# A change to a kernel

A Trainium2 kernel in Tile for eight cores. Each change is traced through the code before it is run; then its result is given, and at the end why.

## The inputs

From the reference program:

~~~python
D_MODEL = 2048
BATCH = 1
SEQ = 256
DEPTH = 1
CHUNK = 64
GLA_HEADS = 4
GLA_DK = D_MODEL // 2 // GLA_HEADS
GLA_DV = D_MODEL // GLA_HEADS
GLA_RANK = 16
GLA_TAU = 16.0
GMLP_BLOCK = 128
GMLP_GROUPS = 4
GMLP_DG = D_MODEL // GMLP_GROUPS
D_FF = ((8 * D_MODEL + 3 * 256 - 1) // (3 * 256)) * 256
PLE_DIM = 256
ALPHA = (2 * DEPTH) ** 0.25
BETA = (8 * DEPTH) ** -0.25
LN_EPS = 1e-5
SPLIT_SIZES = (
    GLA_HEADS * GLA_DK,
    GLA_HEADS * GLA_DK,
    GLA_HEADS * GLA_DV,
    GLA_HEADS * GLA_DV,
    GLA_HEADS * GLA_RANK,
    D_MODEL,
    D_MODEL,
    D_MODEL,
    D_MODEL,
)
D_IN = sum(SPLIT_SIZES)
kernel_name = "hybrid_gla_gmlp_deepnorm_block"
_first_inputs = setup_float32
_narrow_inputs = setup_float32
~~~

The reference program's inputs, by name, type and shape, before any split over the cores:

~~~text
x: bfloat16 [1, 256, 2048]
p: bfloat16 [1, 1, 256, 256]
ln0_g: bfloat16 [2048]
ln0_b: bfloat16 [2048]
w_in: bfloat16 [1, 2048, 14400]
b_in: bfloat16 [1, 14400]
w_f2: bfloat16 [1, 4, 16, 256]
b_f2: bfloat16 [1, 4, 256]
gla_norm_g: bfloat16 [1, 4, 512]
gmlp_ln_g: bfloat16 [1, 4, 512]
gmlp_ln_b: bfloat16 [1, 4, 512]
w_s: bfloat16 [1, 4, 128, 128]
b_s: bfloat16 [1, 4, 128]
w_o: bfloat16 [1, 2048, 2048]
ln1_g: bfloat16 [1, 2048]
ln1_b: bfloat16 [1, 2048]
w_gu: bfloat16 [1, 2048, 11264]
w_down: bfloat16 [1, 5632, 2048]
w_pg: bfloat16 [1, 2048, 2048]
b_pg: bfloat16 [1, 2048]
w_pu: bfloat16 [1, 256, 2048]
ln2_g: bfloat16 [1, 2048]
ln2_b: bfloat16 [1, 2048]
~~~

## The kernel

This version passes the check below.

~~~python
import numpy as np
from concourse import mybir
import concourse.bass as bass
from concourse import replica_groups as rg
ALL = [list(range(8))]
BF = mybir.dt.bfloat16
F32 = mybir.dt.float32
I32 = mybir.dt.int32
AF = mybir.ActivationFunctionType
OP = mybir.AluOpType
PE_Q, SP_Q, DVE_Q, POOL_Q = (mybir.EngineType.PE, mybir.EngineType.SP, mybir.EngineType.DVE,
                            mybir.EngineType.Pool)
ALPHA = 2.0 ** 0.25
EPS = 1e-5
C8 = ("core_a", "core_b", "hbm")
C4 = ("core_a", "core_b")
def input_shard_spec():
    return {
        "w_f2": (None, C4, None, "hbm"),
        "b_f2": (None, C4, "hbm"),
        "gla_norm_g": (None, C4, "hbm"),
        "gmlp_ln_g": (None, C4, "hbm"),
        "gmlp_ln_b": (None, C4, "hbm"),
        "w_s": (None, C4, None, None),
        "b_s": (None, C4, None),
        "w_o": (None, C8, None),
        "w_down": (None, C8, None),
        "w_pg": (None, None, C8),
        "b_pg": (None, C8),
        "w_pu": (None, None, C8),
    }
def _bf16(a):
    import ml_dtypes
    return np.asarray(a, dtype=ml_dtypes.bfloat16)
def kernel(tc, ins, outs):
    nc = tc.nc
    out = outs[0]
    V, A, G, T = nc.vector, nc.scalar, nc.gpsimd, nc.tensor
    eye = np.eye(128, dtype=np.float32)
    ii = np.arange(128)
    sel8 = (ii[:, None] // 8 == ii[None, :] // 8).astype(np.float32) / 2048.0
    eye_d = nc.inline_tensor(_bf16(eye), name="eye")
    sel_d = nc.inline_tensor(sel8.astype(np.float32), name="sel")
    dmas = []
    window = [1100 * 1024]
    hold = []
    def sync_after(i, j):
        tc.add_manual_dep(i.ins, j.ins.name,
                          mybir.DependencyInfo(mybir.DependencyClass.Sync, mybir.DependencyReason.DATA), reason="pace")
    def order_after(i, j):
        tc.add_manual_dep(i.ins, j.ins.name,
                          mybir.DependencyInfo(mybir.DependencyClass.NoSync, mybir.DependencyReason.SCHED_ONLY),
                          reason="order")
    smalls = []
    def wdma(out_ap, in_ap, small=1):
        i = nc.sync.dma_start(out=out_ap, in_=in_ap)
        if hold:
            j = hold.pop()
            if j is not None:
                sync_after(i, j)
        size = 2 * int(np.prod(out_ap.shape))
        for j, n in reversed(dmas):
            size += n
            if size > window[0]:
                sync_after(i, j)
                break
        dmas.append((i, 2 * int(np.prod(out_ap.shape))))
        for _ in range(min(small, len(smalls))):
            nc.sync.dma_start(out=smalls[0][0], in_=smalls[0][1])
            smalls.pop(0)
        return i
    def sdma(out_ap, in_ap):
        smalls.append((out_ap, in_ap))
    import contextlib
    with contextlib.ExitStack() as es:
        P = es.enter_context(tc.sbuf_pool(name="main", bufs=1))
        acc = es.enter_context(tc.psum_pool(name="acc", bufs=4))
        aux = es.enter_context(tc.psum_pool(name="aux", bufs=4))
        es.enter_context(tc.manual_schedule(engines={PE_Q, SP_Q, DVE_Q, POOL_Q}))
        def accT(shape, dt=F32, nm="acc"):
            return acc.tile(shape, dt, name=nm, tag="acc")
        def auxT(shape, dt=F32, nm="aux"):
            return aux.tile(shape, dt, name=nm, tag="aux")
        def sb(shape, dt, nm, tag=None):
            return P.tile(shape, dt, name=nm, tag=tag or nm)
        epsr = sb([128, 1], F32, "epsr")
        V.memset(epsr[:], EPS)
        pre = sb([128, 1], F32, "pre")
        A.activation(pre[:], epsr[:], AF.Sqrt)
        mhalf = sb([128, 2], F32, "mhalf")
        V.memset(mhalf[:], -0.5)
        ones = sb([128, 128], BF, "ones")
        V.memset(ones[:], 1.0)
        I_t = sb([128, 128], BF, "eye_s")
        SEL_t = sb([128, 128], F32, "sel_s")
        I_bf, SEL = I_t[:], SEL_t[:]
        GB = [sb([128, 2, 256], BF, "GB%d" % i) for i in range(3)]
        def gb_src(src):
            return src.rearrange("(n f) -> n f", f=256).unsqueeze(0).broadcast_to([16, 8, 256])
        xs = sb([128, 2, 256], BF, "xs")
        w_in = ins["w_in"][0]
        b_in = ins["b_in"]
        wv = sb([128, 16, 272], BF, "wv", "Swv")
        wpu = sb([128, 2, 256], BF, "wpu")
        pin = sb([128, 2, 256], BF, "pin")
        x_own = ins["x"][0].rearrange("(b q) d -> q b d", b=2)
        for arm in tc.SwitchCoreId([SP_Q], n=128):
            r = arm.logical % 8
            nc.sync.dma_start(out=xs[:], in_=x_own[r * 16:r * 16 + 16].rearrange("t b (n f) -> (t n) b f", f=256))
            nc.sync.dma_start(out=SEL_t[:], in_=sel_d[:, :])
            for q in range(2):
                if q == 1:
                    nc.sync.dma_start(out=GB[0][:, 0, :], in_=gb_src(ins["ln0_g"]))
                    nc.sync.dma_start(out=GB[0][:, 1, :], in_=gb_src(ins["ln0_b"]))
                    nc.sync.dma_start(out=I_t[:], in_=eye_d[:, :])
                    nc.sync.dma_start(out=pin[:], in_=ins["p"][0, 0].rearrange("(b p) n -> p b n", p=128))
                    nc.sync.dma_start(out=wpu[:], in_=ins["w_pu"][0].rearrange("(k p) n -> p k n", p=128))
                    nc.sync.dma_start(out=wv[:, :, 256:272], in_=w_in[:, (r // 2) * 16 + 6144:(r // 2) * 16 + 6160]
                                      .rearrange("(k p) n -> p k n", p=128))
                k0, k1 = (0, 8) if q == 0 else (8, 12)
                nc.sync.dma_start(out=wv[:, k0:k1, 0:256],
                                  in_=w_in[k0 * 128:k1 * 128, r * 256 + 2048:r * 256 + 2304]
                                  .rearrange("(k p) n -> p k n", p=128))
        pid = nc.sync.partition_id()
        MSK_t = sb([128, 128], BF, "msk_s")
        MSK = MSK_t[:]
        EYE_t = sb([128, 128], F32, "eyef_s")
        EYEF = EYE_t[:]
        G.memset(MSK, 1.0)
        G.memset(MSK_t[0:64, 64:128], 0.0)
        def wload(t, c0, base, ncol, step, n_dma=4, small=1):
            kk = 16 // n_dma
            for q in range(n_dma):
                wdma(t[:, q * kk:(q + 1) * kk, c0:c0 + ncol],
                     w_in[q * kk * 128:(q + 1) * kk * 128, bass.ds(pid * step + base, ncol)]
                     .rearrange("(k p) n -> p k n", p=128), small)
        def wcols(nm, base, ncol, step, n_dma=4):
            t = sb([128, 16, ncol], BF, nm, "S" + nm)
            wload(t, 0, base, ncol, step, n_dma)
            return t
        brow = sb([128, 528], BF, "brow")
        V.memset(brow[:], 0.0)
        bs = sb([128, 128], BF, "bs")
        V.memset(bs[:], 0.0)
        vA = sb([3, 128], BF, "vA")
        vB = sb([12, 128], BF, "vB")
        wf2 = sb([16, 128], BF, "wf2")
        ws = sb([128, 128], BF, "ws")
        sdma(brow[0:1, 0:256], b_in[:, bass.ds(pid * 256 + 2048, 256)])
        sdma(brow[0:1, 256:272], b_in[:, bass.ds((pid // 2) * 16 + 6144, 16)])
        for o_, i_ in smalls:
            nc.sync.dma_start(out=o_, in_=i_)
        smalls.clear()
        def rsqrt(v, n, nm):
            y = sb([128, n], F32, nm + "_y")
            G.tensor_tensor(y[:], v, mhalf[:, 0:n], op=OP.pow)
            return y
        def pair(dst, src, nm):
            with tc.collective(replica_groups=ALL, shared_outs=[dst], sems=1, alternate_barrier_sems=True,
                               stream=nm) as cc:
                (r,) = cc.sems
                for arm in tc.SwitchCoreId([mybir.EngineType.Pool], n=128):
                    pi = rg.get_cc_xor_peer_info(arm.logical, 1)
                    cc.remote_dma(dst, src, remote_sem=r, pid=pi.peer_pid, routing_id=pi.peer_routing_id,
                                  dma_engine_mask=pi.peer_dma_mask)
                    cc.wait_inc(r, bin(pi.peer_dma_mask).count("1"), acquire=[dst])
        def bcast(dst, src, stream=None, **kw):
            with tc.collective(replica_groups=ALL, shared_outs=[dst], sems=1, stream=stream) as cc:
                (r,) = cc.sems
                inc = cc.remote_dma_broadcast_einops(dst, src, remote_sem=r, **kw)
                cc.wait_inc(r, inc, acquire=[dst])
        def to_rank0(dst, src, stream):
            with tc.collective(replica_groups=ALL, shared_outs=[dst[:]], sems=1, stream=stream) as cc:
                (s,) = cc.sems
                for arm in tc.SwitchCoreId([mybir.EngineType.Pool], n=128):
                    r = arm.logical % 8
                    if r:
                        pi = rg.get_cc_xor_peer_info(arm.logical, r)
                        cc.remote_dma(dst[:, r, :], src[:], remote_sem=s, pid=pi.peer_pid,
                                      routing_id=pi.peer_routing_id, dma_engine_mask=pi.peer_dma_mask)
                    else:
                        n = sum(bin(rg.get_cc_xor_peer_info(arm.logical + q, q).peer_dma_mask).count("1")
                                for q in range(1, 8))
                        cc.wait_entry_barrier(synchronizes=[dst[:]])
                        cc.wait_inc(s, n, acquire=[dst[:]])
        onesf = sb([128, 256], F32, "onesf")
        V.memset(onesf[:], 1.0)
        seg = [0, 128, 256, 512]
        KT = sb([128, 768], BF, "KT")
        V.memset(KT[:], 0.0)
        fT = [sb([128, 6, 128], BF, "fT%d" % b) for b in range(2)]
        for b in range(2):
            V.memset(fT[b][64:128, 5, :], 0.0)
        warm_ps = auxT([128, 128], F32, "warm")
        def warm(n):
            for _ in range(n):
                T.matmul(warm_ps[:], lhsT=ones[:], rhs=ones[:], start=True, stop=True)
        hO = [sb([128, 256], BF, "hO%d" % b) for b in range(2)]
        hT = [sb([128, 8, 256], BF, "hT%d" % b) for b in range(2)]
        def to_feat(dst, y, between=None):
            pT = auxT([128, 2, 128], BF, "pT")
            for g2 in range(2):
                T.transpose(pT[:, g2, :], y[:, g2 * 128:(g2 + 1) * 128], I_bf)
            if between:
                between()
            return V.tensor_copy(dst.rearrange("p (t n g) -> p g t n", g=2, n=8),
                                 pT[:].rearrange("p g (t n) -> p g t n", n=8))
        pu = sb([128, 2, 256], BF, "pu")
        pTs = sb([128, 2, 256], BF, "pTs")
        def ple_t():
            pT_ = auxT([128, 2, 256], BF, "ppT")
            for kb in range(2):
                for b in range(2):
                    T.transpose(pT_[:, kb, b * 128:(b + 1) * 128], pin[:, b, kb * 128:(kb + 1) * 128], I_bf)
            order_after(A.activation(pre[:], epsr[:], AF.Softplus), A.copy(pTs[:], pT_[:]))
        def ple_up():
            pup = auxT([128, 2, 256], F32, "pup")
            for cb in range(2):
                for kb in range(2):
                    T.matmul(pup[:, cb, :], lhsT=wpu[:, kb, cb * 128:(cb + 1) * 128], rhs=pTs[:, kb, :],
                             start=kb == 0, stop=kb == 1)
            V.tensor_scalar(pu[:], pup[:], 0.5 / ALPHA, None, op0=OP.mult)
        warm(22)
        y0 = [None, None]
        ln0 = []
        for b in range(2):
            s1 = sb([128, 16], F32, "ln0s1%d" % b)
            s2 = sb([128, 16], F32, "ln0s2%d" % b)
            rr = V.reduce_sum(s1[:, 0:1], xs[:, b, :], axis=mybir.AxisListType.X)
            junk = sb([128, 256], BF, "j0%d" % b)
            A.activation(junk[:], xs[:, b, :], AF.Square, accum_out=s2[:, 0:1])
            ln0.append((s1, s2, rr))
        p20 = []
        for b in range(2):
            s1, s2, rr = ln0[b]
            p20.append(auxT([128, 2], F32, "p20"))
            T.matmul(p20[b][:, 0:1], lhsT=SEL, rhs=s1[:, 0:1], start=True, stop=True)
            T.matmul(p20[b][:, 1:2], lhsT=SEL, rhs=s2[:, 0:1], start=True, stop=True)
        warm(8)
        st0 = []
        for b in range(2):
            st0.append((sb([128, 2], F32, "me0%d" % b), sb([128, 1], F32, "nv0%d" % b),
                        sb([128, 1], F32, "sd0%d" % b), sb([128, 256], F32, "t0%d" % b),
                        sb([128, 256], BF, "y0%d" % b)))
        def ln0_stat(b):
            me0, nv0, sd0, t0, y = st0[b]
            V.tensor_copy(me0[:], p20[b][:])
            V.tensor_scalar(nv0[:], me0[:, 0:1], me0[:, 0:1], me0[:, 1:2], op0=OP.mult, op1=OP.subtract)
            return A.activation(sd0[:], nv0[:], AF.Sqrt, scale=-1.0, bias=epsr[:])
        def ln0_y(b):
            me0, nv0, sd0, t0, y = st0[b]
            V.scalar_tensor_tensor(t0[:], xs[:, b, :], me0[:, 0:1], GB[0][:, 0, :], op0=OP.subtract, op1=OP.mult)
            V.reciprocal(sd0[:], sd0[:])
            V.scalar_tensor_tensor(y[:], t0[:], sd0[:, 0:1], GB[0][:, 1, :], op0=OP.mult, op1=OP.add)
        ln0_stat(0)
        ln0_y(0)
        sq_last = ln0_stat(1)
        for b in range(2):
            if b:
                ln0_y(1)
            cp = to_feat(hO[b][:], st0[b][4])
            hold.insert(0, cp)
            bcast(hT[b][:], hO[b][:], stream="g%d" % b, repeat="R p f -> S p R f")
            if b == 0:
                ple_t()
                warm(12)
        ple_up()
        warm(4)
        V.tensor_copy(EYEF, I_bf)
        SEL8 = sb([128, 128], F32, "sel8")
        V.tensor_scalar(SEL8[:], SEL, 256.0, None, op0=OP.mult)
        gzln = sb([128, 2, 256], BF, "gzln")
        pid_a = nc.scalar.partition_id()
        def adma(out_ap, in_ap, after):
            order_after(nc.scalar.dma_start(out=out_ap, in_=in_ap), after)
        kq_base = lambda p: (p % 2) * 1024 + (p // 2) * 256
        adma(vA[0:2, :], b_in[0, bass.ds(kq_base(pid_a), 256)].rearrange("(k p) -> k p", p=128), sq_last)
        adma(vA[2:3, :], ins["b_f2"][0], sq_last)
        adma(wf2[:], ins["w_f2"][0, 0], sq_last)
        sdma(brow[0:1, 272:528], b_in[:, bass.ds(pid * 256 + 8256, 256)])
        wkq = sb([128, 16, 256], BF, "wkq")
        wdma(wv[:, 12:16, 0:256], w_in[1536:2048, bass.ds(pid * 256 + 2048, 256)].rearrange("(k p) n -> p k n", p=128),
             small=0)
        for k0, k1 in ((0, 4), (4, 8), (8, 12), (12, 16)):
            wdma(wkq[:, k0:k1, :], w_in[k0 * 128:k1 * 128, bass.ds(kq_base(pid), 256)].rearrange("(k p) n -> p k n", p=128))
        for i, base in enumerate((4096, 6208, 10304, 12352)):
            sdma(vB[2 * i:2 * i + 2, :], b_in[0, bass.ds(pid * 256 + base, 256)].rearrange("(k p) -> k p", p=128))
        wz = wcols("wz", 8256, 256, 256)
        sdma(vB[8:10, :], ins["gla_norm_g"][0, 0].rearrange("(k p) -> k p", p=128))
        sdma(vB[10:12, :], ins["b_pg"][0].rearrange("(k p) -> k p", p=128))
        sdma(ws[:], ins["w_s"][0, 0])
        sdma(bs[0:1, :], ins["b_s"][0])
        sdma(gzln[:, 0, :], ins["gmlp_ln_g"][0].broadcast_to([128, 256]))
        sdma(gzln[:, 1, :], ins["gmlp_ln_b"][0].broadcast_to([128, 256]))
        wog = wcols("wog", 4096, 256, 256)
        wu = wcols("wu", 6208, 256, 256)
        wga = wcols("wga", 10304, 256, 256)
        wgb = wcols("wgb", 12352, 256, 256)
        window[0] = 900 * 1024
        wo = sb([128, 2, 2048], BF, "wo")
        for cb in range(2):
            for q in range(2):
                wdma(wo[:, cb, q * 1024:(q + 1) * 1024],
                     ins["w_o"][0, cb * 128:(cb + 1) * 128, q * 1024:(q + 1) * 1024])
        for i, n in ((1, "ln1"), (2, "ln2")):
            sdma(GB[i][:, 0, :], gb_src(ins[n + "_g"][0]))
            sdma(GB[i][:, 1, :], gb_src(ins[n + "_b"][0]))
        w_gu = ins["w_gu"][0]
        wgu = sb([128, 16, 1408], BF, "wgu")
        for c0, src, ncol, nd in ((0, 0, 256, 4), (768, 5632, 256, 4), (256, 256, 448, 8), (1024, 5632 + 256, 384, 8),
                                  (704, 5632 + 640, 64, 2)):
            kk = 16 // nd
            for q in range(nd):
                wdma(wgu[:, q * kk:(q + 1) * kk, c0:c0 + ncol],
                     w_gu[q * kk * 128:(q + 1) * kk * 128, bass.ds(pid * 704 + src, ncol)]
                     .rearrange("(k p) n -> p k n", p=128))
        wpg = sb([128, 16, 256], BF, "wpg", "Swz")
        for q in range(4):
            wdma(wpg[:, q * 4:(q + 1) * 4, :],
                 ins["w_pg"][0, q * 512:(q + 1) * 512, :].rearrange("(k p) n -> p k n", p=128))
        wd = [sb([128, 2, 2048], BF, "wd%d" % i, t) for i, t in enumerate(("Swv", "Swog", "Swu"))]
        for g in range(4):
            for i in range(3):
                c = slice(g * 512, (g + 1) * 512)
                if i < 2:
                    wdma(wd[i][:, :, c], ins["w_down"][0, i * 256:(i + 1) * 256, c].rearrange("(k p) n -> p k n", p=128))
                else:
                    wdma(wd[i][:, 0, c], ins["w_down"][0, 512:640, c])
                    wdma(wd[i][0:64, 1, c], ins["w_down"][0, 640:704, c])
        def hk(t, k):
            return t[:].rearrange("p r f -> p (r f)")[:, k::16]
        hooks = []
        def featmm(ps, w, c0, b):
            for k in range(16):
                if k == 12 and hooks:
                    hooks.pop()()
                T.matmul(ps, lhsT=w[:, k, c0:c0 + 128], rhs=hk(hT[b], k), start=k == 0, stop=k == 15)
        def tokmm(ps, w, b0, b, c0=0, n=None):
            n = n or w.shape[2]
            for k in range(16):
                if k == 11 and hooks:
                    hooks.pop()()
                T.matmul(ps, lhsT=hk(hT[b], k), rhs=w[:, k, c0:c0 + n], start=k == 0, stop=False)
            T.matmul(ps, lhsT=ones[:], rhs=brow[:, b0:b0 + n], start=False, stop=True)
        vv = sb([128, 2, 256], BF, "vv")
        fgT = sb([16, 256], BF, "fgT")
        fg = [sb([128, 16], BF, "fg%d" % b) for b in range(2)]
        def fg_t(b):
            pf = auxT([16, 128], BF, "pf")
            T.transpose(pf[:], fg[b][:], I_bf)
            V.tensor_copy(fgT[:, b * 128:(b + 1) * 128], pf[:])
        for b in range(2):
            vp = accT([128, 272], F32, "vp")
            tokmm(vp[:], wv, 0, b)
            V.tensor_copy(fg[b][:], vp[:, 256:272])
            A.copy(vv[:, b, :], vp[:, 0:256])
        vecA = sb([128, 3], F32, "vecA")
        vec = sb([128, 12], F32, "vec")
        half_b = sb([128, 12], F32, "half_b")
        g4 = sb([128, 2], F32, "g4")
        nb2 = sb([128, 1], F32, "nb2")
        def vectors():
            fg_t(0)
            fg_t(1)
            pv = auxT([128, 3], BF, "pvA")
            T.transpose(pv[:], vA[:], I_bf[0:3, 0:3])
            V.tensor_copy(vecA[:], pv[:])
            V.tensor_scalar(nb2[:], vecA[:, 2:3], -1.0, None, op0=OP.mult)
        def vectors_b():
            pv = auxT([128, 12], BF, "pvB")
            T.transpose(pv[:], vB[:], I_bf[0:12, 0:12])
            V.tensor_copy(vec[:], pv[:])
            V.tensor_scalar(half_b[:], vec[:], 0.5, None, op0=OP.mult)
            V.tensor_scalar(g4[:], vec[:, 8:10], 0.25, None, op0=OP.mult)
        gz = sb([128, 2, 256], BF, "gz")
        wsm = sb([128, 128], BF, "wsm")
        send1 = sb([128, 384], BF, "send1")
        recv1 = sb([128, 384], BF, "recv1")
        send2 = sb([128, 2], F32, "send2")
        recv2 = sb([128, 2], F32, "recv2")
        sA, rA = send1[:], recv1[:]
        zs_t = sb([128, 4], F32, "zs_t")
        zr_t = sb([128, 4], F32, "zr_t")
        zst, zr = zs_t[:], zr_t[:]
        zps = {}
        def z_mm(b):
            zps[b] = accT([128, 256], F32, "zp")
            tokmm(zps[b][:], wz, 272, b)
        def z_post(b):
            order_after(A.activation(gz[:, b, :], zps[b][:], AF.Gelu), e_last)
            zs6 = sb([128, 6], F32, "zs6%d" % b)
            V.bn_stats(zs6[:], gz[:, b, :])
            V.bn_aggr(zst[:, 2 * b:2 * b + 2], zs6[:])
        kqp = [accT([128, 2, 128], F32, "kqp%d" % i) for i in range(2)]
        kqs = sb([128, 2, 256], BF, "kqs")
        KQ = [sb([128, 256], BF, n) for n in ("qT", "kT")]
        def kq_mm(blk):
            for b in range(2):
                featmm(kqp[blk][:, b, :], wkq, blk * 128, b)
        def kq_evict(blk):
            V.tensor_scalar(kqs[:, blk, :], kqp[blk][:].rearrange("p a b -> p (a b)"), vecA[:, blk:blk + 1], None,
                            op0=OP.add)
        fp = auxT([128, 256], F32, "fp")
        hooks.append(lambda: T.matmul(fp[:], lhsT=wf2[:], rhs=fgT[:], start=True, stop=True))
        hooks.append(vectors)
        kq_mm(0)
        la = sb([128, 256], F32, "la")
        A.activation(la[:], fp[:], AF.Softplus, scale=-1.0, bias=nb2[:])
        B = sb([128, 256], F32, "Bc")
        V.tensor_tensor_scan(B[:], onesf[:], la[:], 0.0, op0=OP.mult, op1=OP.add)
        Cn = sb([128, 4], F32, "Cn")
        V.tensor_scalar(Cn[:], B[:, 63::64], -1.0 / 16.0, None, op0=OP.mult)
        kq_evict(0)
        kq_mm(1)
        E = sb([128, 768], BF, "E")
        for n in range(4):
            w = 64 * (n + 1)
            e_last = A.activation(E[:, seg[n]:seg[n] + w], B[:, 0:w], AF.Exp, scale=1.0 / 16.0, bias=Cn[:, n:n + 1])
        kq_evict(1)
        with tc.collective(replica_groups=ALL, shared_outs=[KQ[0][:], KQ[1][:]], sems=1, alternate_barrier_sems=True,
                           stream="kq") as cc:
            (r_,) = cc.sems
            for arm in tc.SwitchCoreId([mybir.EngineType.Pool], n=128):
                odd = arm.logical % 2
                n_ = 0
                for x in (1, 0):
                    pi = rg.get_cc_xor_peer_info(arm.logical, x)
                    cc.remote_dma(KQ[odd][:], kqs[:, odd ^ x, :], remote_sem=r_, pid=pi.peer_pid,
                                  routing_id=pi.peer_routing_id, dma_engine_mask=pi.peer_dma_mask)
                    n_ += bin(pi.peer_dma_mask).count("1")
                cc.wait_inc(r_, n_, acquire=[KQ[0][:], KQ[1][:]])
        qT, kT = KQ
        z_mm(0)
        for n in range(4):
            w = 64 * (n + 1)
            V.tensor_tensor(KT[:, seg[n]:seg[n] + w], E[:, seg[n]:seg[n] + w], kT[:, 0:w], op=OP.mult)
        z_post(0)
        ap_ = auxT([128, 384], F32, "ap")
        def a_mm():
            for n in range(4):
                T.matmul(ap_[:, n * 64:(n + 1) * 64], lhsT=KT[:, seg[n]:seg[n] + 128], rhs=qT[:, n * 64:(n + 1) * 64],
                         start=True, stop=True)
            for n in (2, 3):
                T.matmul(ap_[:, 128 + n * 64:192 + n * 64], lhsT=KT[:, seg[n] + 128:seg[n] + 256],
                         rhs=qT[:, n * 64:(n + 1) * 64], start=True, stop=True)
        hooks.append(a_mm)
        z_mm(1)
        sil = [sb([128, 2, 128], BF, "sil%d" % b) for b in range(2)]
        to = [sb([128, 2, 128], BF, "to%d" % b) for b in range(2)]
        ogb = [sb([128, 2, 128], BF, "ogb%d" % b) for b in range(2)]
        ogp = {}
        def og_mm(b, cb):
            if cb == 0:
                ogp[b] = accT([128, 2, 128], F32, "ogp")
            featmm(ogp[b][:, cb, :], wog, cb * 128, b)
        def og_act(b):
            for cb in range(2):
                A.activation(to[b][:, cb, :], ogp[b][:, cb, :], AF.Tanh, scale=0.5, bias=half_b[:, cb:cb + 1])
        def og_post(b):
            for cb in range(2):
                V.tensor_scalar(ogb[b][:, cb, :], ogp[b][:, cb, :], vec[:, cb:1 + cb], None, op0=OP.add)
        def sil_post(b):
            V.scalar_tensor_tensor(sil[b][:], to[b][:], 1.0, ogb[b][:], op0=OP.add, op1=OP.mult)
        V.tensor_scalar(sA, ap_[:], 1.0 / 16.0, None, op0=OP.mult)
        pair(recv1[:], send1[:], "x1")
        z_post(1)
        pair(zr_t[:], zs_t[:], "xz")
        V.tensor_tensor(wsm[:], ws[:], MSK, op=OP.mult)
        wsT = sb([128, 128], BF, "wsT")
        def ws_t():
            pw = auxT([128, 128], BF, "pw")
            T.transpose(pw[:], wsm[:], I_bf)
            V.tensor_copy(wsT[:], pw[:])
        Ab = sb([128, 384], BF, "Ab")
        osq = sb([128, 2, 256], BF, "osq")
        og_ = sb([128, 2, 256], BF, "og_")
        zn = sb([128, 2, 256], BF, "zn")
        def o_mm():
            V.tensor_tensor(Ab[:], sA, rA, op=OP.add)
            op_ = auxT([128, 2, 256], F32, "op")
            for cb in range(2):
                T.matmul(op_[:, cb, :], lhsT=vv[:, 0, cb * 128:(cb + 1) * 128], rhs=Ab[:, 0:256], start=True,
                         stop=False)
                T.matmul(op_[:, cb, 128:256], lhsT=vv[:, 1, cb * 128:(cb + 1) * 128], rhs=Ab[:, 256:384],
                         start=False, stop=True)
            A.activation(osq[:], op_[:], AF.Square)
            return op_
        def og_scale(op_):
            for cb in range(2):
                V.tensor_scalar(og_[:, cb, :], op_[:, cb, :], g4[:, cb:cb + 1], None, op0=OP.mult)
        zmv = sb([128, 2, 2], F32, "zmv")
        zd = sb([128, 4], F32, "zd")
        zv = sb([128, 2], F32, "zv")
        ors = {}
        def z_var():
            V.tensor_tensor(zd[:], zst, zr, op=OP.subtract)
            V.tensor_tensor(zmv[:].rearrange("p a b -> p (a b)"), zst, zr, op=OP.add)
            V.scalar_tensor_tensor(zv[:], zd[:, 0::2], 0.25, zd[:, 0::2], op0=OP.mult, op1=OP.mult)
            V.tensor_scalar(zmv[:], zmv[:], 0.5, None, op0=OP.mult)
            V.scalar_tensor_tensor(zv[:], zv[:], EPS, zmv[:, :, 1], op0=OP.add, op1=OP.add)
        def z_rs():
            ors["z"] = rsqrt(zv[:], 2, "zrs")
        def z_norm(b):
            V.tensor_scalar(zn[:, b, :], gz[:, b, :], zmv[:, b, 0:1], ors["z"][:, b:b + 1],
                            op0=OP.subtract, op1=OP.mult)
            V.tensor_tensor(zn[:, b, :], zn[:, b, :], gzln[:, 0, :], op=OP.mult)
            V.tensor_tensor(zn[:, b, :], zn[:, b, :], gzln[:, 1, :], op=OP.add)
        def o_stats():
            ssp = auxT([128, 2], F32, "ssp")
            for b in range(2):
                for cb in range(2):
                    T.matmul(ssp[:, b:b + 1], lhsT=osq[:, cb, b * 128:(b + 1) * 128], rhs=ones[:, 0:1],
                             start=cb == 0, stop=cb == 1)
            V.tensor_scalar(send2[:], ssp[:], 1.0 / 512.0, EPS / 2.0, op0=OP.mult, op1=OP.add)
            pair(recv2[:], send2[:], "x2")
        def o_rs():
            ov = sb([128, 2], F32, "ov")
            V.tensor_tensor(ov[:], send2[:], recv2[:], op=OP.add)
            ors["o"] = rsqrt(ov[:], 2, "ors")
        mT = [sb([128, 2, 128], BF, "mT%d" % b) for b in range(2)]
        def pieces(nm, tag):
            return [[sb([128, 8, 128], BF, "%s%d%d" % (nm, b, g), "%s%d%d" % (tag, b, g)) for g in range(2)]
                    for b in range(2)]
        sd, rv = pieces("sd", "sx"), pieces("rv", "rx")
        gu = [sb([128, 2, 128], BF, "gu%d" % b) for b in range(2)]
        ta = [sb([128, 2, 128], BF, "ta%d" % b) for b in range(2)]
        tb = [sb([128, 2, 128], BF, "tb%d" % b) for b in range(2)]
        Pm = [sb([128, 2, 128], BF, "Pm%d" % b) for b in range(2)]
        yb = [sb([128, 2, 128], BF, "yb%d" % b) for b in range(2)]
        gps = {}
        def gate(w, nm, b, half=None):
            for cb in range(2) if half is None else (half,):
                if cb == 0:
                    gps[nm, b] = accT([128, 2, 128], F32, nm)
                featmm(gps[nm, b][:, cb, :], w, cb * 128, b)
        def u_part(b, half=None):
            gate(wu, "up", b, half)
            for cb in range(2) if half != 0 else ():
                A.activation(gu[b][:, cb, :], gps["up", b][:, cb, :], AF.Gelu, bias=vec[:, 2 + cb:3 + cb])
        def ga_part(b, half=None):
            gate(wga, "gap", b, half)
            for cb in range(2) if half != 0 else ():
                A.activation(ta[b][:, cb, :], gps["gap", b][:, cb, :], AF.Tanh, scale=0.5,
                             bias=half_b[:, 4 + cb:5 + cb])
        def spatial(b):
            sgp = auxT([128, 2, 128], F32, "sgp")
            for cb in range(2):
                T.matmul(sgp[:, cb, :], lhsT=ones[:], rhs=bs[:], start=True, stop=False)
                T.matmul(sgp[:, cb, :], lhsT=zn[:, b, cb * 128:(cb + 1) * 128], rhs=wsT[:], start=False, stop=True)
            gps["sg", b] = sgp
        def y_pre(b):
            V.scalar_tensor_tensor(yb[b][:], gu[b][:], 0.5, gps["sg", b][:], op0=OP.mult, op1=OP.mult)
        def gla_pre(b):
            V.tensor_tensor(Pm[b][:], og_[:, :, b * 128:(b + 1) * 128], sil[b][:], op=OP.mult)
        def gla_pre2(b):
            V.scalar_tensor_tensor(Pm[b][:], ta[b][:], 1.0, Pm[b][:], op0=OP.add, op1=OP.mult)
        def gla_rs(b):
            rbp = auxT([128, 128], F32, "rbp")
            T.matmul(rbp[:], lhsT=ors["o"][:, b:b + 1].broadcast_to([128, 128]), rhs=EYEF, start=True, stop=True)
            gps["rb", b] = rbp
        def gla_mul(b):
            V.tensor_tensor(Pm[b][:], Pm[b][:], gps["rb", b][:].unsqueeze(1).broadcast_to([128, 2, 128]), op=OP.mult)
        def gb_part(b, half):
            ps = accT([128, 128], F32, "gbp")
            featmm(ps[:], wgb, half * 128, b)
            A.activation(tb[b][:, half, :], ps[:], AF.Tanh, scale=0.5, bias=half_b[:, 6 + half:7 + half])
        def m_out(b, cb):
            V.scalar_tensor_tensor(yb[b][:, cb, :], tb[b][:, cb, :], 1.0, yb[b][:, cb, :], op0=OP.add, op1=OP.mult)
            V.tensor_tensor(mT[b][:, cb, :], Pm[b][:, cb, :], yb[b][:, cb, :], op=OP.add)
        def evict_send(dst, ps, n0, nn, use_v):
            o = dst[:].rearrange("p s (t n) -> p s t n", n=8)[:, :, :, n0:n0 + nn]
            i = ps[:].rearrange("p k (s t) -> p s t k", t=16)
            if use_v:
                V.tensor_scalar(o, i, 1.0 / ALPHA, None, op0=OP.mult)
            else:
                A.mul(o, i, 1.0 / ALPHA)
        def send(src, dst, nm):
            bcast(dst[:], src[:], stream=nm, rearrange="R p S f -> S p R f")
        def wo_piece(b, g2):
            for n0 in (0, 4):
                ps = accT([128, 4, 128], F32, "wops")
                for j in range(4):
                    nb = 2 * (n0 + j) + g2
                    for cb in range(2):
                        T.matmul(ps[:, j, :], lhsT=wo[:, cb, nb * 128:(nb + 1) * 128], rhs=mT[b][:, cb, :],
                                 start=cb == 0, stop=cb == 1)
                evict_send(sd[b][g2], ps, n0, 4, n0 == 0)
            send(sd[b][g2], rv[b][g2], "a%d%d" % (b, g2))
        def wo_late():
            ps = [[accT([128, 4, 128], F32, "wops") for q in range(2)] for g2 in range(2)]
            def part(cb, g2):
                for q in range(2):
                    for j in range(4):
                        nb = 2 * (4 * q + j) + g2
                        T.matmul(ps[g2][q][:, j, :], lhsT=wo[:, cb, nb * 128:(nb + 1) * 128], rhs=mT[1][:, cb, :],
                                 start=cb == 0 and j == 0, stop=cb == 1 and j == 3)
            part(0, 0)
            part(0, 1)
            for g2 in range(2):
                part(1, g2)
                for q in range(2):
                    evict_send(sd[1][g2], ps[g2][q], 4 * q, 4, q == 0)
                send(sd[1][g2], rv[1][g2], "a1%d" % g2)
        class Red:
            pass
        def red_sum(r, nm, terms, g2):
            if g2 == 0:
                r.nm = nm
                r.pr = {}
                r.bn = sb([128, 2, 6], F32, nm + "bn")
                r.mv = sb([128, 2], F32, nm + "mv")
            r.pr[g2] = auxT([128, 128], F32, nm + "pr%d" % g2)
            for j, (l, rr) in enumerate(terms):
                T.matmul(r.pr[g2][:], lhsT=l, rhs=rr, start=j == 0, stop=j == len(terms) - 1)
            V.bn_stats(r.bn[:, g2, :], r.pr[g2][:])
            if g2:
                V.bn_aggr(r.mv[:], r.bn[:].rearrange("p a b -> p (a b)"))
                V.scalar_tensor_tensor(r.mv[:, 1:2], r.mv[:, 0:1], r.mv[:, 0:1], r.mv[:, 1:2], op0=OP.mult, op1=OP.add)
        def red_norm(r, g, bb, sqrt=False, between=None):
            p2 = auxT([128, 2], F32, r.nm + "p2")
            T.matmul(p2[:], lhsT=SEL8[:], rhs=r.mv[:], start=True, stop=True)
            me = sb([128, 2], F32, r.nm + "me")
            if sqrt:
                V.tensor_copy(me[:], p2[:])
            else:
                V.tensor_copy(me[:, 0:1], p2[:, 0:1])
                V.tensor_scalar(me[:, 1:2], p2[:, 1:2], EPS / ALPHA ** 2, None, op0=OP.add)
            v = sb([128, 1], F32, r.nm + "v")
            V.scalar_tensor_tensor(v[:], me[:, 0:1], me[:, 0:1], me[:, 1:2], op0=OP.mult, op1=OP.subtract, reverse1=True)
            t = sb([128, 256], F32, r.nm + "t", "lnt")
            y = sb([128, 256], BF, r.nm + "y")
            if sqrt:
                rs = sb([128, 1], F32, r.nm + "rs")
                A.activation(rs[:], v[:], AF.Sqrt, bias=epsa[:])
            else:
                rs = rsqrt(v[:], 1, r.nm + "rs")
            for g2 in range(2):
                c = slice(g2 * 128, (g2 + 1) * 128)
                V.scalar_tensor_tensor(t[:, c], r.pr[g2][:], me[:, 0:1], g[:, c], op0=OP.subtract, op1=OP.mult)
            if sqrt:
                V.reciprocal(rs[:], rs[:])
            if between:
                between()
            V.scalar_tensor_tensor(y[:], t[:], rs[:, 0:1], bb, op0=OP.mult, op1=OP.add)
            return y
        epsa = sb([128, 1], F32, "epsa")
        V.memset(epsa[:], EPS / ALPHA ** 2)
        h1O = [sb([128, 256], BF, "h1O%d" % b) for b in range(2)]
        h1T = [sb([128, 8, 256], BF, "h1T%d" % b, "hy%d" % b) for b in range(2)]
        red = {}
        def ln1_sum(b, g2):
            if g2 == 0:
                red[b] = Red()
            red_sum(red[b], "l1%d" % b, [(hO[b][:, g2::2], I_bf)] + [(rv[b][g2][:, R, :], I_bf) for R in range(8)], g2)
        def ln1_stat(b):
            red[b].y = red_norm(red[b], GB[1][:, 0, :], GB[1][:, 1, :],
                                between=(lambda: gla_pre2(1)) if b == 0 else None)
        def ln1_out(b):
            if b == 0:
                to_feat(h1O[b][:], red[b].y, lambda: m_out(1, 0))
            else:
                to_feat(h1O[b][:], red[b].y)
            bcast(h1T[b][:], h1O[b][:], stream="b%d" % b, repeat="R p f -> S p R f")
        sd2, rv2 = pieces("sdf", "sx"), pieces("rvf", "rx")
        sdp = [sb([128, 8, 32], BF, "sdp%d" % b) for b in range(2)]
        rvp = [sb([128, 8, 32], BF, "rvp%d" % b) for b in range(2)]
        def gu_group(b, cg, at={}):
            ps = accT([128, 4, 128], F32, "gups")
            if cg < 2:
                cols = [c + (2 * cg + j) * 128 for c in (0, 768) for j in range(2)]
            else:
                cols = [512, 768 + 512, 640]
            for j, c in enumerate(cols):
                if j in at:
                    at[j]()
                for k in range(16):
                    T.matmul(ps[:, j, :], lhsT=wgu[:, k, c:c + 128], rhs=hk(h1T[b], k), start=k == 0, stop=k == 15)
            sg = sb([128, 2, 128], BF, "sg%d%d" % (b, cg), "sg%d" % cg)
            if cg < 2:
                A.activation(sg[:], ps[:, 0:2, :], AF.Silu)
                V.tensor_tensor(fT[b][:, 2 * cg:2 * cg + 2, :], sg[:], ps[:, 2:4, :], op=OP.mult)
            else:
                A.activation(sg[:, 0, :], ps[:, 0, :], AF.Silu)
                A.activation(sg[0:64, 1, :], ps[0:64, 2, :], AF.Silu)
                V.tensor_tensor(fT[b][:, 4, :], sg[:, 0, :], ps[:, 1, :], op=OP.mult)
                V.tensor_tensor(fT[b][0:64, 5, :], sg[0:64, 1, :], ps[64:128, 2, :], op=OP.mult)
        def pg_group(b):
            pg = accT([128, 2, 128], F32, "pgps")
            for cb in range(2):
                for k in range(16):
                    T.matmul(pg[:, cb, :], lhsT=wpg[:, k, cb * 128:(cb + 1) * 128], rhs=hk(h1T[b], k),
                             start=k == 0, stop=k == 15)
            tg = sb([128, 2, 128], BF, "tg%d" % b, "tg")
            for cb in range(2):
                A.activation(tg[:, cb, :], pg[:, cb, :], AF.Tanh, scale=0.5, bias=half_b[:, 10 + cb:11 + cb])
                V.scalar_tensor_tensor(sdp[b][:, :, cb::2],
                                       tg[:, cb, :].rearrange("p (s t) -> p s t", t=16), 1.0,
                                       pu[:, cb, b * 128:(b + 1) * 128].rearrange("p (s t) -> p s t", t=16),
                                       op0=OP.add, op1=OP.mult)
            bcast(rvp[b][:], sdp[b][:], stream="e%d" % b, rearrange="R p S f -> S p R f")
        def wd_piece(b, g2, n0):
            for m0, nn in ((n0, 4),) if g2 == 0 or n0 == 0 else ((4, 2), (6, 2)):
                ps = accT([128, nn, 128], F32, "wdps")
                for j in range(nn):
                    nb = 2 * (m0 + j) + g2
                    for kt in range(6):
                        T.matmul(ps[:, j, :], lhsT=wd[kt // 2][:, kt % 2, nb * 128:(nb + 1) * 128],
                                 rhs=fT[b][:, kt, :], start=kt == 0, stop=kt == 5)
                evict_send(sd2[b][g2], ps, m0, nn, m0 in (0, 6) if g2 else m0 == 0)
            if n0 == 4:
                send(sd2[b][g2], rv2[b][g2], "c%d%d" % (b, g2))
        yall = [sb([128, 8, 256], BF, "yall%d" % b, ("Swga", "Swgb")[b]) for b in range(2)]
        plts = {}
        def ple_sum(b):
            plt = plts[b] = sb([128, 2, 128], BF, "plt%d" % b)
            V.tensor_copy(plt[:].rearrange("p g (t r) -> p g t r", r=8),
                          rvp[b][:].rearrange("p r (t g) -> p g t r", g=2))
        def ln2_sum(b, g2):
            if g2 == 0:
                red[b + 2] = Red()
            red_sum(red[b + 2], "l2%d" % b, [(h1O[b][:, g2::2], I_bf), (plts[b][:, g2, :], I_bf)] +
                    [(rv2[b][g2][:, R, :], I_bf) for R in range(8)], g2)
        def ln2_out(b):
            y = red_norm(red[b + 2], GB[2][:, 0, :], GB[2][:, 1, :], sqrt=b == 1)
            to_rank0(yall[b], y, "d%d" % b)
            o3 = out[0, b * 128:(b + 1) * 128, :].rearrange("t d -> (t d)").rearrange("(r p f) -> p r f", r=8, p=128)
            nc.sync.dma_start(out=o3[:, 0, :], in_=y[:])
            nc.sync.dma_start(out=o3[:, 1:8, :], in_=yall[b][:, 1:8, :])
        og_mm(0, 0)
        hooks.append(vectors_b)
        og_mm(0, 1)
        og_act(0)
        ws_t()
        u_part(0, 0)
        op_ = o_mm()
        og_post(0)
        hooks.append(o_stats)
        u_part(0, 1)
        z_var()
        z_rs()
        sil_post(0)
        og_scale(op_)
        gla_pre(0)
        ga_part(0)
        o_rs()
        z_norm(0)
        gla_pre2(0)
        og_mm(1, 0)
        gb_part(0, 0)
        gb_part(0, 1)
        spatial(0)
        gla_rs(0)
        y_pre(0)
        gla_mul(0)
        og_mm(1, 1)
        m_out(0, 0)
        m_out(0, 1)
        z_norm(1)
        og_act(1)
        wo_piece(0, 0)
        wo_piece(0, 1)
        og_post(1)
        sil_post(1)
        u_part(1)
        spatial(1)
        gla_rs(1)
        y_pre(1)
        gla_pre(1)
        gla_mul(1)
        ln1_sum(0, 0)
        ga_part(1, 0)
        ln1_sum(0, 1)
        ga_part(1, 1)
        ln1_stat(0)
        gb_part(1, 0)
        hooks.append(lambda: ln1_out(0))
        gb_part(1, 1)
        m_out(1, 1)
        wo_late()
        gu_group(0, 0)
        gu_group(0, 1, {0: lambda: ln1_sum(1, 0), 1: lambda: ln1_sum(1, 1), 3: lambda: ln1_stat(1)})
        gu_group(0, 2, {1: lambda: ln1_out(1)})
        for bb in range(2):
            V.memset(yall[bb][:], 0.0)
        V.memset(wd[2][64:128, 1, :], 0.0)
        pg_group(0)
        gu_group(1, 0)
        for g2 in range(2):
            for n0 in (0, 4):
                wd_piece(0, g2, n0)
        ple_sum(0)
        gu_group(1, 1)
        gu_group(1, 2, {1: lambda: ln2_sum(0, 0), 2: lambda: ln2_sum(0, 1)})
        ln2_out(0)
        pg_group(1)
        wd_piece(1, 0, 0)
        wd_piece(1, 0, 4)
        ple_sum(1)
        wd_piece(1, 1, 0)
        wd_piece(1, 1, 4)
        warm(6)
        ln2_sum(1, 0)
        warm(16)
        ln2_sum(1, 1)
        ln2_out(1)
~~~

## The check

Each version is built for the chip and then run in the instruction-level simulator with its race detector on. The run must end, and the outputs must be finite and agree with the reference within bounds. A version can fail by a data race, a semaphore race, a deadlock, NaN or inf, wrong values, a read of memory that it has not written, or a refusal by the build. The simulator fills memory that was never written with NaN and refuses most reads of bytes that still belong to an earlier tile. Tile gives a tile its slot at its first write; tiles of one tag take their slots in the order in which the code first writes them, while other ready work may be reordered; a deadlock over slots is found when the kernel is built.

## Change 1, to the kernel above

~~~diff
--- before.py
+++ after.py
@@ -332,14 +332,14 @@
         hooks = []
         def featmm(ps, w, c0, b):
             for k in range(16):
-                if k == 12 and hooks:
-                    hooks.pop()()
+                if hooks and k == hooks[-1][0]:
+                    hooks.pop()[1]()
                 T.matmul(ps, lhsT=w[:, k, c0:c0 + 128], rhs=hk(hT[b], k), start=k == 0, stop=k == 15)
         def tokmm(ps, w, b0, b, c0=0, n=None):
             n = n or w.shape[2]
             for k in range(16):
-                if k == 11 and hooks:
-                    hooks.pop()()
+                if hooks and k == hooks[-1][0]:
+                    hooks.pop()[1]()
                 T.matmul(ps, lhsT=hk(hT[b], k), rhs=w[:, k, c0:c0 + n], start=k == 0, stop=False)
             T.matmul(ps, lhsT=ones[:], rhs=brow[:, b0:b0 + n], start=False, stop=True)
         vv = sb([128, 2, 256], BF, "vv")
@@ -401,8 +401,8 @@
             V.tensor_scalar(kqs[:, blk, :], kqp[blk][:].rearrange("p a b -> p (a b)"), vecA[:, blk:blk + 1], None,
                             op0=OP.add)
         fp = auxT([128, 256], F32, "fp")
-        hooks.append(lambda: T.matmul(fp[:], lhsT=wf2[:], rhs=fgT[:], start=True, stop=True))
-        hooks.append(vectors)
+        hooks.append((12, lambda: T.matmul(fp[:], lhsT=wf2[:], rhs=fgT[:], start=True, stop=True)))
+        hooks.append((12, vectors))
         kq_mm(0)
         la = sb([128, 256], F32, "la")
         A.activation(la[:], fp[:], AF.Softplus, scale=-1.0, bias=nb2[:])
@@ -443,7 +443,7 @@
             for n in (2, 3):
                 T.matmul(ap_[:, 128 + n * 64:192 + n * 64], lhsT=KT[:, seg[n] + 128:seg[n] + 256],
                          rhs=qT[:, n * 64:(n + 1) * 64], start=True, stop=True)
-        hooks.append(a_mm)
+        hooks.append((11, a_mm))
         z_mm(1)
         sil = [sb([128, 2, 128], BF, "sil%d" % b) for b in range(2)]
         to = [sb([128, 2, 128], BF, "to%d" % b) for b in range(2)]
@@ -727,14 +727,14 @@
             nc.sync.dma_start(out=o3[:, 0, :], in_=y[:])
             nc.sync.dma_start(out=o3[:, 1:8, :], in_=yall[b][:, 1:8, :])
         og_mm(0, 0)
-        hooks.append(vectors_b)
+        hooks.append((12, vectors_b))
         og_mm(0, 1)
         og_act(0)
         ws_t()
         u_part(0, 0)
         op_ = o_mm()
         og_post(0)
-        hooks.append(o_stats)
+        hooks.append((12, o_stats))
         u_part(0, 1)
         z_var()
         z_rs()
@@ -747,11 +747,10 @@
         gla_pre2(0)
         og_mm(1, 0)
         gb_part(0, 0)
+        hooks.append((8, lambda: (spatial(0), gla_rs(0))))
         gb_part(0, 1)
-        spatial(0)
-        gla_rs(0)
+        gla_mul(0)
         y_pre(0)
-        gla_mul(0)
         og_mm(1, 1)
         m_out(0, 0)
         m_out(0, 1)
@@ -767,33 +766,35 @@
         y_pre(1)
         gla_pre(1)
         gla_mul(1)
+        ga_part(1, 0)
         ln1_sum(0, 0)
-        ga_part(1, 0)
         ln1_sum(0, 1)
+        hooks.append((13, lambda: ln1_stat(0)))
         ga_part(1, 1)
-        ln1_stat(0)
         gb_part(1, 0)
-        hooks.append(lambda: ln1_out(0))
+        hooks.append((6, lambda: ln1_out(0)))
         gb_part(1, 1)
         m_out(1, 1)
         wo_late()
         gu_group(0, 0)
-        gu_group(0, 1, {0: lambda: ln1_sum(1, 0), 1: lambda: ln1_sum(1, 1), 3: lambda: ln1_stat(1)})
+        gu_group(0, 1, {1: lambda: ln1_sum(1, 0), 2: lambda: ln1_sum(1, 1), 3: lambda: ln1_stat(1)})
         gu_group(0, 2, {1: lambda: ln1_out(1)})
         for bb in range(2):
             V.memset(yall[bb][:], 0.0)
         V.memset(wd[2][64:128, 1, :], 0.0)
         pg_group(0)
         gu_group(1, 0)
+        gu_group(1, 1)
         for g2 in range(2):
             for n0 in (0, 4):
                 wd_piece(0, g2, n0)
         ple_sum(0)
-        gu_group(1, 1)
-        gu_group(1, 2, {1: lambda: ln2_sum(0, 0), 2: lambda: ln2_sum(0, 1)})
+        gu_group(1, 2)
+        ln2_sum(0, 0)
+        pg_group(1)
+        ln2_sum(0, 1)
+        wd_piece(1, 0, 0)
         ln2_out(0)
-        pg_group(1)
-        wd_piece(1, 0, 0)
         wd_piece(1, 0, 4)
         ple_sum(1)
         wd_piece(1, 1, 0)
~~~

### Trace

1. The hunks in order.
 - `featmm`/`tokmm`: hooks become `(k, fn)`; the top entry fires when its own k is reached.
 - The `fp`, `vectors`, `a_mm`, `vectors_b` and `o_stats` hooks get their old positions, 12 or 11.
 - `spatial(0)` and `gla_rs(0)` move into a hook at k=8 of `gb_part(0, 1)` (aux tiles `sgp`, `rbp`); `gla_mul(0)` now precedes `y_pre(0)`.
 - `ga_part(1, 0)` moves before `ln1_sum(0, 0)`; `ln1_stat(0)` becomes a hook at k=13 of `ga_part(1, 1)`.
 - `ln1_out(0)` fires at k=6 instead of 12 in `gb_part(1, 1)`.
 - In `gu_group(0, 1)`, the two `ln1_sum(1, ·)` calls shift from j=0,1 to j=1,2.
 - `gu_group(1, 1)` moves before the four `wd_piece(0, ·, ·)`; `ln2_sum(0, 0)` and `ln2_sum(0, 1)` leave the hooks of `gu_group(1, 2)`; `pg_group(1)` and `wd_piece(1, 0, 0)` now come before `ln2_out(0)`.

2. Does the new hook test pop the right closures? Before `kq_mm(0)` the list is [(12, fp), (12, vectors)]. In the first `featmm` (b=0), k=0..11 do not match; at k=12 `hooks.pop()[1]()` runs `vectors`. The test is an `if`, evaluated once per k, so fp waits. In b=1, k=12 runs the fp matmul, after `fgT` and `wf2` have their writers in `vectors` and `adma`. The list is empty for `kq_mm(1)` and `z_mm(0)`. `a_mm` at 11 fires in `z_mm(1)`'s `tokmm`. `vectors_b` fires at 12 in `og_mm(0, 1)`, ahead of `og_act(0)`, which reads `half_b`. `o_stats` fires in `u_part(0, 1)`, after `o_mm()` wrote `osq`. The mechanism is equivalent for these five.

3. Hook at 8 in `gb_part(0, 1)`. One `featmm` with half=1 runs; at k=8 `spatial(0)` writes `sgp` and `gla_rs(0)` writes `rbp`, both aux tiles, in the middle of the `gbp` accumulation. Could their `start=True` clear the bits of `gbp`? The Trainium skill's PSUM page says a `first_mm` matmul clears only its own 2 KiB bank on the quadrants it writes. `gbp` is an acc tile, and PSUM tiles are padded to one bank, so the banks differ. The operands: `zn[0]` comes from `z_norm(0)`, `wsT` from `ws_t()`, `ors["o"]` from `o_rs()`, all called earlier. `EYEF` is written early. That suspicion is closed by the differing banks, and the operands `ors["o"]` and `zn[0]` by the call order `o_rs()`, `z_norm(0)`, then `gb_part(0, 1)`.

4. `gla_mul(0)` before `y_pre(0)`. `gla_mul` writes `Pm[0]` and reads `rbp`; `y_pre` writes `yb[0]` and reads `gu[0]` and `sgp`. No shared destination exists, and `m_out(0, ·)` follows both. The swap changes no value.

5. `ga_part(1, 0)` calls `gate(wga, "gap", 1, 0)`: cb=0 allocates `gps["gap", 1]` from acc and fills half 0. The activation loop is `for cb in range(2) if half != 0 else ()`, which is empty for half=0. So no part of `ta[1]` is written here. The two `ln1_sum(0, ·)` calls then write two aux tiles `pr0`, `pr1` and the statistics; both `rv[0][g2]` have been requested by `wo_piece(0, ·)`. No trouble yet.

6. Next `hooks.append((13, lambda: ln1_stat(0)))` and `ga_part(1, 1)`. `gate(wga, "gap", 1, 1)` runs `featmm(gps["gap", 1][:, 1, :], wga, 128, 1)`. For k=0..12 matmuls are issued. At k=13 the hook fires, before matmuls 13, 14 and 15. What does `ln1_stat(0)` issue? It calls `red_norm(red[0], ..., between=(lambda: gla_pre2(1)) if b == 0 else None)`. b is 0, so `between()` runs `gla_pre2(1)`:
 `V.scalar_tensor_tensor(Pm[b][:], ta[b][:], 1.0, Pm[b][:], op0=OP.add, op1=OP.mult)`.
 This reads all of `ta[1]`, [128, 2, 128] bf16.

7. Who writes `ta[1]` before this? Its only writer is in `ga_part`: `A.activation(ta[b][:, cb, :], gps["gap", b][:, cb, :], AF.Tanh, ...)`, run after `gate(...)` returns. For b=1 the half=0 call writes nothing (step 5), and the half=1 call writes both cb only after k=15. The hook sits inside `gate`, so the instruction for the read is traced before either write. `ta1` has its own tag through `sb(..., "ta%d" % b)`, with one slot and one tile, so no older content belongs to that name.

8. Could dependency tracking reverse them? Tile builds RAW edges from accesses already traced. At the read no write of `ta[1]` exists, so no RAW edge can be made; the later activation instead becomes a WAR successor of the read. Data flow agrees: the activation needs matmuls 13 to 15, traced later still. The DVE queue is under `manual_schedule`, so the read keeps its place. Is there another call of `gla_pre2(1)` that repairs the value? The calls are `gla_pre2(0)` in the main sequence and this one only. The read is therefore of bytes never written, on every schedule; Tile gives `ta[1]` its slot only at its first write, which comes after. The simulator's NaN fill would otherwise flow through `Pm[1]`, `mT[1]` and `wo_late()`.

9. The rest, briefly. `ln1_out(0)` at k=6 of `gb_part(1, 1)`: `red[0].y` is set by then, and `m_out(1, 0)` reads `tb[1][:, 0, :]`, written by `gb_part(1, 0)`; it also uses `Pm[1]`, already faulty. In `gu_group(0, 1)`, `cols` has four entries, so j=1,2,3 all fire, sums before stat. `gu_group(1, 1)` before the `wd_piece(0, ·)` calls writes `fT[1]` while those read `fT[0]`. `ln2_sum(0, 0)` needs `plts[0]`, made by `ple_sum(0)` ahead of it. Between it and `ln2_out(0)`, `pg_group(1)` and `wd_piece(1, 0, 0)` take acc tiles only; aux holds two `pr` tiles and then `p2`, three of four. `evict_send` into `sd2[1][0]` uses tag `sx10`, whose earlier tile is read by the `a10` send. Nothing further is found.

10. Weighing. The hook mechanism, the gate reorder and the tail reorder hold. The certain fault is `gla_pre2(1)`, dragged inside `ga_part(1, 1)` ahead of the only activations that write `ta[1]`. The forecast is a refused read of never-written memory, with NaN as the nearest alternative label if the read itself were let through.

Verdict before the run: it reads memory that it has not written, or goes out of bounds (chance of passing: 3 in 100).

### Result

The version read memory that it had not written, or went out of bounds.

~~~text
concourse.bass_interp.WorkerFailure: Worker process crashed during simulation: 1 (exit code 1), 2 (exit code 1), 3 (exit code 1), 4 (exit code 1), 5 (exit code 1), 6 (exit code 1), 7 (exit code 1), 8 (exit code 1)
Worker 1 raised RuntimeError: Attempt to read data for sbuf tensor ta1_2806 (id: 120) accessed memory that's uninitialized
(The other workers' errors are in this exception's `raised`, and on stderr.)
~~~

## Trying a fix

Steps 6 to 8 already found this fault: `ta1` in the message is `ta[1]`, read by `gla_pre2(1)` inside the k=13 hook. The repair keeps that hook, but issues `gla_pre2(1)` after `ga_part(1, 1)` has traced both Tanh writes.

~~~diff
--- before.py
+++ after.py
@@ -654,6 +654,5 @@
             red_sum(red[b], "l1%d" % b, [(hO[b][:, g2::2], I_bf)] + [(rv[b][g2][:, R, :], I_bf) for R in range(8)], g2)
         def ln1_stat(b):
-            red[b].y = red_norm(red[b], GB[1][:, 0, :], GB[1][:, 1, :],
-                                between=(lambda: gla_pre2(1)) if b == 0 else None)
+            red[b].y = red_norm(red[b], GB[1][:, 0, :], GB[1][:, 1, :])
         def ln1_out(b):
             if b == 0:
@@ -772,4 +771,5 @@
         hooks.append((13, lambda: ln1_stat(0)))
         ga_part(1, 1)
+        gla_pre2(1)
         gb_part(1, 0)
         hooks.append((6, lambda: ln1_out(0)))
~~~

Both halves of `ta[1]` now have writers before the read, and `gla_pre2(1)` still precedes both `m_out(1, ·)` calls. No tile is added. `warm_ps` stays live until `warm(16)`, so three aux slots remain until then; `pr0`, `pr1` and `p2` fill exactly those, and earlier tiles have their readers queued before. The moved tail collectives could still hide a race, but their buffers and streams stay separate, so passing is likely. Chance of passing: 87 in 100.

The patched version passed the check.

The run confirms that reading `ta[1]` after `ga_part(1, 1)` meets the check; the patched version was not run on a chip. The patch cures the fault and keeps every moved hook. It gives up only the place of `gla_pre2(1)` between the products and the final add of `red_norm`. The `between` lambda of `ln1_out(0)`, ahead of `m_out(1, 0)`, would be another place; no run tested it.

## Why change 1 failed

The rule is that Tile orders a read only behind writes already traced, so a closure fired inside a matmul loop cannot read what the code after that loop writes. Before the change, `ln1_stat(0)` stood after `ga_part(1, 1)`, and that call order alone protected the read.

A chip would be harmed too, by the code's own data flow (not run): the multiply would take whatever bytes lay there and carry them into `Pm[1]`, `mT[1]` and the output projection.

The trace in hindsight. The forecast was right, and steps 6 to 8 decided it.

One false step is small. Step 9 says "aux holds two `pr` tiles and then `p2`, three of four", but it leaves out `warm_ps`. That aux tile is first written by `warm(22)` and is written again by `warm(6)` and `warm(16)` after `ln2_out(0)`, so it keeps its slot. At `ln2_out(0)` all four aux slots are in use, which still fits.

The patched version keeps the moved hooks and the tail order of change 1 and passes, which settles the doubts of steps 3, 4 and 9 as far as the simulator goes.

To carry over. When a call is moved into a hook that fires inside another function's matmul loop, open every closure it carries, such as a `between` argument, and check that each tile read there is written by code that runs before that read, whether ahead of the hook or earlier inside it, and not by code after the loop.
